# A change to a kernel

A Trainium2 kernel in raw Bass. Each change is traced through the code before it is run; then its result is given, and at the end why.

## The inputs

From the reference program:

~~~python
D_MODEL = 1024
BATCH = 1
SEQ = 4096
DEPTH = 1
DEC_BATCH = 1
DEC_SEQ = 64
PAST_LEN = 512
CHUNK = 64
GROUP_W = D_MODEL // 4
D_MIX = 4 * GROUP_W
N_SPLITS = 11
IN_COLS = N_SPLITS * GROUP_W
CONV_A_W = 3
CONV_B_W = 31
POOL_WINDOWS = (2, 4, 8, 16)
POOL_GROUPS = len(POOL_WINDOWS)
POOL_CH = GROUP_W // POOL_GROUPS
POOL_HIST = max(POOL_WINDOWS) - 1
N_MEM = 256
MEM_HEADS = 4
MEM_HEAD_DIM = GROUP_W // MEM_HEADS
EPS = 1e-6
kernel_name = 'hymba_conv_pool_memory_streaming_encoder'
_drawn_inputs = setup_inputs
def setup_inputs(seed: int = 0) -> dict:
    key = jax.random.key(seed)
    ks = jax.random.split(key, 24)
    f = jnp.float32
    nrm = lambda k, shape, scale: jax.random.normal(k, shape, f) * scale
    return {
        'x_prompt': nrm(ks[0], (BATCH, SEQ, D_MODEL), 1.0),
        'x_sample': nrm(ks[1], (DEC_BATCH, DEC_SEQ, D_MODEL), 1.0),
        'mem_prompt': nrm(ks[2], (BATCH, N_MEM, D_MODEL), 1.0),
        'state_conv_a': nrm(ks[3], (DEPTH, DEC_BATCH, CONV_A_W - 1, GROUP_W), 1.0),
        'state_conv_b': nrm(ks[4], (DEPTH, DEC_BATCH, CONV_B_W - 1, GROUP_W), 1.0),
        'state_pool': nrm(ks[5], (DEPTH, DEC_BATCH, POOL_HIST, GROUP_W), 1.0),
        'cache_mem_k': nrm(ks[6], (DEPTH, DEC_BATCH, N_MEM, MEM_HEADS, MEM_HEAD_DIM), 1.0),
        'cache_mem_v': nrm(ks[7], (DEPTH, DEC_BATCH, N_MEM, MEM_HEADS, MEM_HEAD_DIM), 1.0),
        'norm_g': 1.0 + nrm(ks[8], (DEPTH, D_MODEL), 0.05),
        'w_in': nrm(ks[9], (DEPTH, D_MODEL, IN_COLS), D_MODEL ** -0.5),
        'conv_a_w': nrm(ks[10], (DEPTH, CONV_A_W, GROUP_W), CONV_A_W ** -0.5),
        'conv_b_w': nrm(ks[11], (DEPTH, CONV_B_W, GROUP_W), CONV_B_W ** -0.5),
        'conv_b_bias': nrm(ks[12], (DEPTH, GROUP_W), 0.02),
        'ln_b_g': 1.0 + nrm(ks[13], (DEPTH, GROUP_W), 0.05),
        'ln_b_b': nrm(ks[14], (DEPTH, GROUP_W), 0.02),
        'pool_w': nrm(ks[15], (DEPTH, POOL_GROUPS, POOL_CH, POOL_CH), POOL_CH ** -0.5),
        'pool_bias': nrm(ks[16], (DEPTH, GROUP_W), 0.02),
        'pool_scale': 1.0 + nrm(ks[17], (DEPTH, GROUP_W), 0.1),
        'mem_norm_g': 1.0 + nrm(ks[18], (DEPTH, D_MODEL), 0.05),
        'w_mem_k': nrm(ks[19], (DEPTH, D_MODEL, GROUP_W), D_MODEL ** -0.5),
        'w_mem_v': nrm(ks[20], (DEPTH, D_MODEL, GROUP_W), D_MODEL ** -0.5),
        'w_out': nrm(ks[21], (DEPTH, D_MIX, D_MODEL), D_MIX ** -0.5),
        'final_norm_g': 1.0 + nrm(ks[22], (D_MODEL,), 0.05),
    }
def setup_inputs(seed=0):
    import zlib
    import numpy as np
    out = dict(_drawn_inputs(seed))
    spreads = {}
    factors = {'state_pool': 2.917,
     'conv_b_bias': 8.0,
     'ln_b_g': 5.349,
     'ln_b_b': 21.346,
     'pool_bias': 8.0,
     'state_conv_a': 2.729,
     'cache_mem_k': 3.6,
     'cache_mem_v': 2.778,
     'pool_scale': 3.488}
    for name, (base, spread) in spreads.items():
        noise = np.random.default_rng([zlib.crc32(name.encode()), seed]).standard_normal(out[name].shape)
        drawn = base * np.exp(spread * noise) if base else spread * noise
        out[name] = __import__('jax').numpy.asarray(drawn.astype(out[name].dtype))
    for name, factor in factors.items():
        out[name] = (out[name] * factor).astype(out[name].dtype)
    return out
~~~

## The kernel

This version passes the check below. Parts that the changes do not touch are left out, as marked.

~~~python
from contextlib import ExitStack
import concourse.bass as bass
from concourse import mybir
F32 = mybir.dt.float32
F32R = mybir.dt.float32r
F16 = mybir.dt.float16
BF16 = mybir.dt.bfloat16
I32 = mybir.dt.int32
ACT = mybir.ActivationFunctionType
ALU = mybir.AluOpType
AX = mybir.AxisListType
P = 128
D = 1024
KT = D // P
GW = 256
CT = GW // P
NG = 11
FT = NG * CT
SEQ, SAMPLE = 4096, 64
N = 256
CHUNKS = SEQ // N
LAST = CHUNKS - 1
TA, TB, HP = 3, 31, 15
HA, HB = TA - 1, TB - 1
HEADS, HD, NMEM = 4, 64, 256
PAIRS, MT = HEADS // 2, NMEM // P
WINDOWS = (2, 4, 8, 16)
EPS = 1e-6
HALF = 512
# ... lines 30 to 48 stand in the diff
NR = TA + TB + 5
MAGIC = 0x5F3759DF
NEWTON = 3
RSQRT = 4 + 2 * NEWTON
EXP_MASK = 0x7F800000
G_TOP, W_TOP, INV_SHIFT = 200 << 23, 205 << 23, 24 << 23
TINY = 2.0 ** -86
SCRATCH = 1024
def encoder_program(nc, x_prompt, x_sample, mem_prompt, state_conv_a, state_conv_b, state_pool,
# ... lines 58 to 62 left out
    with ctx:
        def sb(name, shape, dt=F32):
            return ctx.enter_context(nc.sbuf_tensor(name, shape, dt))
        def sem(name):
            return ctx.enter_context(nc.semaphore(name))
        w_hl = sb("w_hl", [P, 2, FT, KT, P], F16)
# ... lines 69 to 72 left out
        ring = sb("ring", [P, RING, 2, HALF], F32R)
        wo_hi, wo_lo = ring[:, :, 0], ring[:, :, 1]
        wo_split = nc.dram_tensor("wo_split", (PIECES, P, 2, HALF), F32).ap()
        h_hi = sb("h_hi", [P, KT, N], F16)
        h_lo = sb("h_lo", [P, KT, N], F16)
        y_hi = sb("y_hi", [P, KT, N], F32R)
        y_lo = sb("y_lo", [P, KT, N], F32R)
# ... lines 80 to 93 left out
        ya = sb("ya", [P, CT, N])
        yc = sb("yc", [P, CT, N])
        gate = sb("gate", [P, 3, CT, N])
# ... lines 97 to 130 left out
        sps = ctx.enter_context(nc.psum_tensor("sps", [P, 2, HALF], F32))
        qps = ctx.enter_context(nc.psum_tensor("qps", [P, 2, HALF], F32))
        ops = ctx.enter_context(nc.psum_tensor("ops", [P, HALF], F32))
        mem_t = [sps[:, 0, :], sps[:, 1, :], qps[:, 0, :], qps[:, 1, :]]
# ... lines 135 to 137 left out
            def at(self, i, k):
                return i * self.per + k
        def signal(name, per=1):
            return Signal(name, per)
        def needed(value):
            return type(value) is not int or value > 0
# ... lines 144 to 159 left out
        u_ready = signal("u_ready", len(SLOTS))
        s_ready, pt_ready, pv_ready, o_piece = signal("s_ready", 2), signal("pt_ready", 2), signal("pv_ready", 2), signal("o_piece", PIECES)
# ... lines 162 to 165 left out
        ac_ok, va_ok, conv_a, ag_ok, ya_ok = signal("ac_ok"), signal("va_ok"), signal("conv_a", 4 * CT), signal("ag_ok"), signal("ya_ok")
# ... lines 167 to 169 left out
        q_hi, q_lo, nmax_ok, exp_ok, rcp_ok, p_ok = (
            signal("q_hi"), signal("q_lo"), signal("nmax_ok", 2), signal("exp_ok", 4), signal("rcp_ok", 4), signal("p_ok", 4))
        pt_hi_ok, pt_lo_ok, xg_ok, yx_ok = signal("pt_hi_ok", 4), signal("pt_lo_ok", 4), signal("xg_ok"), signal("yx_ok")
        y_hi_ok, y_lo_ok = signal("y_hi_ok", 4), signal("y_lo_ok", 4)
        raw_in = [signal(f"raw_in{b}") for b in range(RAW)]
        wo_hi_ok, wo_lo_ok, wo_kept = signal("wo_hi_ok"), signal("wo_lo_ok"), signal("wo_kept")
        wo_in = [signal(f"wo_in{b}", 16 * PIECES // RING) for b in range(RING)]
        res_in, stored = [signal(f"res_in{t}", 16) for t in range(2)], [signal(f"stored{t}", 16) for t in range(2)]
        r_ok, o_sq, o_v, o_ok = signal("r_ok", 4), signal("o_sq", 2), signal("o_v", RSQRT + 2 * NEWTON), signal("o_ok")
        def slot(i, name):
            if type(i) is int and i == 0:
                n = FIRST.index(name)
                return n + 1, U[n % 3]
            k = SLOTS.index(name)
            if type(i) is int and i == CHUNKS:
                return NFIRST + len(SLOTS) * (CHUNKS - 1) - 2 + k + 1, U[(NFIRST - 2 + k) % 3]
            return (i - 1) * len(SLOTS) + NFIRST + k + 1, U[(NFIRST + k) % 3]
        EMPTIED = {"b_a": (sig_ok, 1), "b_v": (glu_ok, 1), "x_q": (q_lo, 1), "c_u": (cu_ok, 1),
                   "a_c": (ac_ok, 1), "a_x": (va_ok, 1), "a_b": (conv_a, 4 * CT), "a_g": (ag_ok, 1),
                   "mix": (mix_ok, 1), "b_g": (bg_ok, 1), "zf": (zt_ok, 1), "c_g": (cg_ok, 1),
                   "x_g": (xg_ok, 1), "zb": (zs_ok, 1)}
        EMPTIED |= {f"w{g}": (wscl_ok, 3 * g + 1) for g in range(NG)}
        def emptied(i, name):
            if type(i) is int and i == 0:
                n = FIRST.index(name) - 3
                if n < 0:
                    return None
                name, j = FIRST[n], 0
                if name[0] == "n":
                    name, j = "t" + name[1], 1
            else:
                k = SLOTS.index(name)
                order = SLOTS[:-2] if type(i) is int and i == CHUNKS else SLOTS
                if k >= 3:
                    name, j = SLOTS[k - 3], i + (SLOTS[k - 3] in ("t0", "t1", "t2", "t3"))
                else:
                    name = order[k - 3]
                    j = i if name[0] == "t" else i - 1
            if name[0] == "t" and name[1:].isdigit():
                return h_lo_ok.sem, h_lo_ok.at(j, int(name[1]) + 1)
            s, c = EMPTIED[name]
            return s.sem, s.at(j, c)
        def tiles(n):
            return [(t, t * P, min(P, n - t * P)) for t in range((n + P - 1) // P)]
        w_in_v = w_in[0].rearrange("(k p) (f c) -> f p k c", p=P, c=P)
        w_out_v = w_out[0].rearrange("(k p) (h c) -> h k p c", p=P, c=HALF)
        def pos(name):
            return ORDER.index(name) * CT
# ... lines 218 to 227 left out
        def _(sp):
# ... lines 229 to 249 left out
            sp.wait_ge(u_ready.sem, FIRST.index("t1") + 1)
# ... lines 251 to 255 left out
            for g in range(4):
                q = (g % 2) * HD
                sp.dma_start(ya[q:q + HD, 0, (g // 2) * P + q:(g // 2) * P + q + HD], pool_w[0, g]).then_inc(pw_in.sem, 16)
# ... lines 259 to 263 left out
            for k in range(4, KT):
                load_memory_weights(k)
            sp.wait_ge(kw_lo.sem, KT)
# ... lines 267 to 270 left out
            def store_states(k, outs):
                sp.wait_ge(st_ok.sem, 2 * k + 2)
                (a, b, c) = outs
                sp.dma_start(b[0, 0], ya[0:HB, 0, :]).then_inc(stored_st.sem, 16)
                sp.dma_start(c[0, 0], ya[0:HP, 1, :]).then_inc(stored_st.sem, 16)
                sp.dma_start(a[0, 0], yc[0:HA, 0, :]).then_inc(stored_st.sem, 16)
            def keep(q):
                sp.wait_ge(wo_lo_ok.sem, q + 1)
                sp.dma_start(wo_split[q], ring[:, q % RING].bitcast(F32)).then_inc(wo_kept.sem, 16)
            def sync_chunk(i, n, x_here, y_here, x_next, x_after):
                first = type(i) is int and i == 0
                if first:
                    sp.wait_ge(wlo_ok.sem, FT)
                for t, _, m in tiles(n):
                    if not first:
                        sp.wait_ge(stored[t].sem, stored[t].at(i, 0))
                    sp.dma_start(ob[0:m, t, :], x_here[t]).then_inc(res_in[t].sem, 16)
                if first:
# ... lines 289 to 295 stand in the diff
                        sp.dma_start(raws[q % RAW], w_out_v[half, k]).then_inc(raw_in[q % RAW].sem, 16)
# ... lines 297 to 303 stand in the diff
                        sp.dma_start(z[0:HB, 0, :], state_conv_b[0, 0]).then_inc(st_in.sem, 16)
                        sp.dma_start(z[0:HP, 1, :], state_pool[0, 0]).then_inc(st_in.sem, 16)
                        sp.dma_start(yc[0:HA, 1, :], state_conv_a[0, 0]).then_inc(st_in.sem, 16)
                    if q == 8 and x_next is not None:
                        v = NFIRST - 2 if type(i) is int and i == 0 else i * len(SLOTS) + NFIRST - 2
                        sp.wait_ge(u_ready.sem, v)
                        sp.dma_start(xb[:, :], x_next).then_inc(x_in.sem, 16)
                if first:
                    for q in range(PIECES - RAW, PIECES):
                        keep(q)
                if x_after is not None:
                    sp.wait_ge(u_ready.sem, i * len(SLOTS) + NFIRST)
                    sp.dma_start(xb[0:x_after.shape[0], :], x_after).then_inc(x_in.sem, 16)
                if type(i) is int and i >= LAST:
                    store_states(i - LAST, ((new_a_p, new_b_p, new_c_p), (new_a_s, new_b_s, new_c_s))[i - LAST])
# ... lines 319 to 321 left out
            def prompt_chunk(i, here, nxt, after):
                sync_chunk(i, N, [x_prompt[0, bass.ds(h, P), :] for h in here], [y_prompt[0, bass.ds(h, P), :] for h in here],
                           x_prompt[0, bass.ds(nxt, P), :] if nxt is not None else None,
                           x_prompt[0, bass.ds(after, P), :] if after is not None else x_sample[0] if nxt is not None else None)
            prompt_chunk(0, [0, P], N + P, 2 * N)
            sp.wait_ge(wo_kept.sem, 16 * PIECES)
            with sp.Fori(1, LAST - 1) as i:
                h0, h1, nx, af = (sp.snap(i * N + t) for t in (0, P, N + P, 2 * N))
                prompt_chunk(i, [h0, h1], nx, af)
            prompt_chunk(LAST - 1, [(LAST - 1) * N, (LAST - 1) * N + P], LAST * N + P, None)
            prompt_chunk(LAST, [LAST * N, LAST * N + P], None, None)
            sync_chunk(CHUNKS, SAMPLE, [x_sample[0, :, :]], [y_sample[0, :, :]], None, None)
            sp.wait_ge(stored_st.sem, 96)
            sp.wait_ge(kv_in.sem, 64)
            sp.wait_ge(stored[0].sem, stored[0].at(CHUNKS + 1, 0))
            sp.wait_ge(stored[1].sem, stored[1].at(CHUNKS, 0))
        @block.tensor
        def _(pe):
            def three(out, a_hi, a_lo, b_hi, b_lo, first, last):
                nc.tensor.matmul(out, a_hi, b_hi, start=first, stop=False)
                nc.tensor.matmul(out, a_hi, b_lo, start=False, stop=False)
                return nc.tensor.matmul(out, a_lo, b_hi, start=False, stop=last)
            def transposes(i, names, j, rows=xb):
                m = j[1]
                pe.wait_ge(x_scaled.sem, j[0] + 1)
                for h, name in enumerate(names):
                    free = emptied(i, name)
                    if free:
                        pe.wait_ge(*free)
                    _, bank = slot(i, name)
                    for k in range(4):
                        c = (4 * h + k) * P
                        ins = nc.tensor.transpose(bank[:, k * P:k * P + m], rows[0:m, c:c + P], ident[0:m, 0:m])
                    ins.then_inc(u_ready.sem, 1)
# ... lines 356 to 379 left out
            def scores(i, n, p):
# ... lines 381 to 387 left out
                else:
                    pe.wait_ge(exp_ok.sem, exp_ok.at(i, nt))
# ... lines 390 to 395 left out
            def probs_t(i, n, p):
# ... lines 397 to 400 left out
                else:
                    pe.wait_ge(pt_lo_ok.sem, pt_lo_ok.at(i, 2))
                pe.wait_ge(p_ok.sem, p_ok.at(i, (p + 1) * nt))
                for t, t0, m in tiles(n):
                    b = (p * nt + t) % 2
                    for h in range(2):
                        for k in range(MT):
                            ins = nc.tensor.transpose(qps[:, h, k * N + t0:k * N + t0 + m],
                                                      probs[0:m, b, h, k * P:(k + 1) * P], ident[0:m, 0:m])
                ins.then_inc(pt_ready.sem, 1)
            def attend(i, n, p):
                if p == 0:
                    if needed(yx_ok.at(i, 0)):
                        pe.wait_ge(yx_ok.sem, yx_ok.at(i, 0))
                pe.wait_ge(pt_lo_ok.sem, pt_lo_ok.at(i, 2 * p + 2))
                for h in range(2):
                    for k in range(MT):
                        v = slice(h * HD, h * HD + P)
                        ins = three(ops[:, p * N:p * N + n], v_hi[:, k, p, v], v_lo[:, k, p, v],
                                    pt_hi[:, h, k, 0:n], pt_lo[:, h, k, 0:n],
                                    (h, k) == (0, 0), (h, k) == (1, MT - 1))
                ins.then_inc(pv_ready.sem, 1)
            def mix(i, n):
                free = emptied(i, "mix")
                if free:
                    pe.wait_ge(*free)
                _, bank = slot(i, "mix")
                pe.wait_ge(d_lo.sem, d_lo.at(i, 1))
                if type(i) is int and i == 0:
                    pe.wait_ge(pw_ok.sem, 2)
                for c in range(CT):
                    ins = three(bank[:, c * N:c * N + n], pw_hi[:, c, :], pw_lo[:, c, :],
                                dq_hi[:, c, 0:n], dq_lo[:, c, 0:n], True, True)
                ins.then_inc(u_ready.sem, 1)
            def z_rows(i, n):
                free = emptied(i, "zf")
                if free:
                    pe.wait_ge(*free)
                _, bank = slot(i, "zf")
                pe.wait_ge(conv_step.sem, conv_step.at(i, 2 * TB))
                for t, t0, m in tiles(n):
                    for c in range(CT):
                        ins = nc.tensor.transpose(bank[0:m, t * GW + c * P:t * GW + (c + 1) * P],
                                                  z[:, c, t0:t0 + m], ident[:, :])
                ins.then_inc(u_ready.sem, 1)
            def z_back(i, n):
                free = emptied(i, "zb")
                if free:
                    pe.wait_ge(*free)
                _, bank = slot(i, "zb")
                pe.wait_ge(zt_ok.sem, zt_ok.at(i, 1))
                for t, t0, m in tiles(n):
                    for c in range(CT):
# ... lines 454 to 482 stand in the diff
                else:
                    pe.wait_ge(kv_in.sem, 64)
                    pe.wait_ge(yx_ok.sem, yx_ok.at(LAST, 1))
                for p in range(PAIRS):
                    for t in range(MT):
                        ins = nc.tensor.transpose(ops[:, p * NMEM + t * P:p * NMEM + (t + 1) * P],
                                                  (kv, kv_s)[k][:, t, p * P:(p + 1) * P], ident[:, :])
                ins.then_inc(ktp.sem, 1)
# ... lines 491 to 497 left out
            def memory_products():
                pe.wait_ge(mn_lo.sem, 4)
                for k in range(KT):
                    pe.wait_ge(kw_lo.sem, k + 1)
                    for t in range(MT):
                        ins = three(sps[:, t, :], y_hi[:, k, t * P:(t + 1) * P], y_lo[:, k, t * P:(t + 1) * P],
                                    wo_hi[:, k % WST, :], wo_lo[:, k % WST, :], k == 0, k == KT - 1)
                    ins.then_inc(kvp.sem, 1)
            def chunk(i, n, nxt):
                first = type(i) is int and i == 0
                def prj(name):
                    project(i, n, name)
                    g = ORDER.index(name) + AHEAD
                    if first and g < NG:
                        weight_sums(g)
                project(i, n, "b_a")
                if first:
# ... lines 515 to 518 left out
                prj("b_v")
                prj("x_q")
                if first:
                    memory_products()
                prj("c_u")
                if first:
                    keys_t(0)
# ... lines 526 to 528 left out
                prj("a_c")
                prj("a_x")
                probs_t(i, n, 0)
                scores(i, n, 1)
                prj("a_b")
                attend(i, n, 0)
                prj("a_g")
                probs_t(i, n, 1)
# ... lines 537 to 550 stand in the diff
                        ins = nc.tensor.transpose(sps[0:ln, b, off + c * P:off + (c + 1) * P],
                                                  src[:, c, n:n + ln], ident[:, :])
                ins.then_inc(stp.sem, 1)
            pe.wait_ge(ident_ok.sem, 2)
            transposes(0, ("t0", "t1"), (0, P), ob[:, 0])
            transposes(0, ("t2", "t3"), (1, P), ob[:, 1])
# ... lines 557 to 560 left out
            for c in range(CT):
                ins = nc.tensor.transpose(ops[:, c * NR:(c + 1) * NR], z[0:NR, 0, c * P:(c + 1) * P], ident[0:NR, 0:NR])
            ins.then_inc(ctr.sem, 1)
            def next_tiles(i, names=("t0", "t1", "t2", "t3")):
                return [(names[0:2], (2 * i + 4, P)), (names[2:4], (2 * i + 5, P))]
            chunk(0, N, next_tiles(0, ("n0", "n1", "n2", "n3")))
            with pe.Fori(1, LAST) as i:
                chunk(i, N, next_tiles(i))
            chunk(LAST, N, [(("t0", "t1"), (2 * LAST + 4, SAMPLE))])
            pe.wait_ge(r_ok.sem, r_ok.at(LAST, 2))
# ... lines 571 to 573 left out
            for c in range(CT):
                nc.tensor.transpose(ops[:, c * P:c * P + HB], z[0:HB, 0, c * P:(c + 1) * P], ident[0:HB, 0:HB])
                nc.tensor.transpose(ops[:, c * P + 32:c * P + 32 + HP], z[0:HP, 1, c * P:(c + 1) * P], ident[0:HP, 0:HP])
                ins = nc.tensor.transpose(ops[:, c * P + 64:c * P + 64 + HA], yc[0:HA, 1, c * P:(c + 1) * P], ident[0:HA, 0:HA])
            ins.then_inc(stp.sem, 1)
            pe.wait_ge(v_l.sem, 2)
            pe.wait_ge(hist_ok.sem, hist_ok.at(CHUNKS, 3))
            chunk(CHUNKS, SAMPLE, [])
            pe.wait_ge(r_ok.sem, r_ok.at(CHUNKS, 2))
            states_out(SAMPLE)
        @block.scalar
        def _(act):
            def at(i, name):
                n, bank = slot(i, name)
                act.wait_ge(u_ready.sem, n)
                return bank[:, :].rearrange("p (c n) -> p c n", c=CT)
# ... lines 590 to 609 left out
            def piece_hi(q):
                act.wait_ge(raw_in[q % RAW].sem, 16 * (q // RAW + 1))
                if q >= RING:
                    act.wait_ge(o_piece.sem, q - RING + 1)
                    act.wait_ge(wo_kept.sem, 16 * (q - RING + 1))
                nc.scalar.activation(wo_hi[:, q % RING, :], raws[q % RAW], ACT.Copy).then_inc(wo_hi_ok.sem, 1)
# ... lines 616 to 627 left out
            def exps(i, n, p):
                nt = len(tiles(n))
                for t, t0, m in tiles(n):
# ... lines 631 to 646 left out
                    ins.then_inc(exp_ok.sem, 1)
            def probs_hi(i, n, p):
                act.wait_ge(pt_ready.sem, pt_ready.at(i, p + 1))
                if needed(pv_ready.at(i, p)):
                    act.wait_ge(pv_ready.sem, pv_ready.at(i, p))
# ... lines 652 to 654 left out
            def y_high(i, n, k, src, s):
                act.wait_ge(s.sem, s.at(i, 1))
                nc.scalar.activation(y_hi[:, k:k + CT, 0:n], src, ACT.Copy).then_inc(y_hi_ok.sem, 1)
            def keys_values_hi(k):
                act.wait_ge(ktp.sem, k + 1)
                if k == 1:
                    act.wait_ge(pv_ready.sem, pv_ready.at(LAST, 2))
# ... lines 662 to 670 left out
            def states_ok(k):
                act.wait_ge(stp.sem, 2 * k + 1)
                nc.scalar.activation(ya[0:HB, 0, :], sps[0:HB, 0, 0:GW], ACT.Copy)
                nc.scalar.activation(ya[0:HP, 1, :], sps[0:HP, 0, GW:2 * GW], ACT.Copy).then_inc(st_ok.sem, 1)
                nc.scalar.activation(yc[0:HA, 0, :], sps[0:HA, 1, 0:GW], ACT.Copy).then_inc(st_ok.sem, 1)
            def memory_hi(t):
                for h in range(2):
                    src = mem_t[2 * t + h].rearrange("p (k c) -> p k c", k=4)
                    act.wait_ge(mt_ready.sem, 2 * t + h + 1)
                    nc.scalar.activation(y_hi[:, 4 * h:4 * h + 4, t * P:(t + 1) * P], src, ACT.Copy).then_inc(mn_hi.sem, 1)
            def kw(k):
# ... lines 682 to 685 left out
                nc.scalar.activation(wo_hi[:, k % WST, :], raw[:, b, :], ACT.Copy).then_inc(kw_hi.sem, 1)
            def chunk(i, n, nxt):
                first = type(i) is int and i == 0
# ... lines 689 to 693 left out
                if needed(y_lo_ok.at(i, 0)):
                    act.wait_ge(y_lo_ok.sem, y_lo_ok.at(i, 0))
                if type(i) is int and i == CHUNKS:
                    act.wait_ge(v_l.sem, 2)
                scaled_out(i, n, "b_a", gate[:, 0, :, 0:n], ACT.Sigmoid, sig_ok)
                prepare(0)
                if first:
# ... lines 701 to 705 left out
                if nxt:
                    squares(nxt[0][1], nxt[0][3], i)
                scaled_out(i, n, "x_q", dq_hi[:, :, 0:n], ACT.Copy, q_hi)
                prepare(2)
                if first:
                    for k in range(4, KT):
                        kw(k)
                    act.wait_ge(pw_in.sem, 64)
                    nc.scalar.activation(pw_hi[:, :, :], ya[:, 0, :].rearrange("p (c m) -> p c m", c=CT), ACT.Copy).then_inc(pw_ok.sem, 1)
                    act.wait_ge(kvp.sem, KT)
                    nc.scalar.activation(kv[:, :, :], sps[:, :, :], ACT.Copy).then_inc(kv_ok.sem, 2)
# ... lines 717 to 719 left out
                scaled_out(i, n, "c_u", cu[:, :, HP:HP + n], ACT.Copy, cu_ok)
                prepare(3)
                if first:
                    keys_values_hi(0)
                exps(i, n, 0)
                scaled_out(i, n, "a_c", gate[:, 1, :, 0:n], ACT.Copy, ac_ok)
# ... lines 726 to 733 left out
                scaled_out(i, n, "a_g", gate[:, 2, :, 0:n], ACT.Silu, ag_ok)
# ... lines 735 to 738 left out
                u = at(i, "mix")
# ... lines 740 to 744 left out
                scaled_out(i, n, "b_g", gate[:, 0, :, 0:n], ACT.Silu, bg_ok)
                y_high(i, n, 0, ya[:, :, 0:n], ya_ok)
                act.wait_ge(va_ok.sem, va_ok.at(i, 1))
                scaled_out(i, n, "c_g", gate[:, 1, :, 0:n], ACT.Silu, cg_ok)
                if first:
                    for q in range(RAW):
                        piece_hi(q)
# ... lines 752 to 757 stand in the diff
                                               scale=cst[:, c, R_LNG:R_LNG + 1], bias=cst[:, c, R_LNB:R_LNB + 1])
                ins.then_inc(zs_ok.sem, 1)
                if nxt:
# ... lines 761 to 767 stand in the diff
                if first:
                    for q in range(KT + 2, PIECES):
                        piece_hi(q)
                if type(i) is int and i == LAST:
                    keys_values_hi(1)
                if len(nxt) > 1:
                    rows_hi(i, nxt[1][0], *nxt[1][1:])
# ... lines 775 to 778 left out
                for t, _, m in tiles(n):
                    if needed(o_sq.at(i, t)):
                        act.wait_ge(o_sq.sem, o_sq.at(i, t))
                    if nxt:
                        act.wait_ge(x_sq.sem, nxt[-1][1] + 1)
                    nc.scalar.activation(junk[0:m, :], ob[0:m, t, :], ACT.Square,
                                         accum_out=O_SQ[0:m, t:t + 1]).then_inc(o_sq.sem, 1)
                if type(i) is int and i >= LAST:
                    states_ok(i - LAST)
# ... lines 788 to 793 left out
            rows_hi(0, ("t0", "t1"), 0, 0, P)
            w_squares(1)
            rows_hi(0, ("t2", "t3"), 1, 1, P)
            w_high(0)
            act.wait_ge(ctr.sem, 1)
            nc.scalar.activation(cst[:, :, :], ops[:, 0:CT * NR].rearrange("p (c r) -> p c r", c=CT), ACT.Copy).then_inc(cev.sem, 1)
# ... lines 800 to 804 left out
            def next_tiles(i, names=("t0", "t1", "t2", "t3")):
                return [(names[0:2], 2 * i + 4, 0, P), (names[2:4], 2 * i + 5, 1, P)]
            chunk(0, N, next_tiles(0, ("n0", "n1", "n2", "n3")))
            with act.Fori(1, LAST) as i:
                chunk(i, N, next_tiles(i))
            chunk(LAST, N, [(("t0", "t1"), 2 * LAST + 4, 0, SAMPLE)])
            chunk(CHUNKS, SAMPLE, [])
        @block.vector
        def _(dve):
            def at(i, name):
                n, bank = slot(i, name)
                dve.wait_ge(u_ready.sem, n)
                return bank[:, :].rearrange("p (c n) -> p c n", c=CT)
            def rsqrt(s, i, k, sq, v, w, y, mul, add=EPS):
                if needed(s.at(i, k)):
                    dve.wait_ge(s.sem, s.at(i, k))
                nc.vector.tensor_scalar(w, sq, mul, add, ALU.mult, ALU.add).then_inc(s.sem, 1)
                nc.vector.tensor_scalar(v, sq, -0.5 * mul, -0.5 * add, ALU.mult, ALU.add).then_inc(s.sem, 1)
# ... lines 823 to 825 left out
                nc.vector.tensor_scalar(y.bitcast(I32), y.bitcast(I32), -1.0, float(MAGIC), ALU.mult, ALU.add).then_inc(s.sem, 1)
                cols = y.shape[1]
                for r in range(2 * NEWTON):
                    for c in range(cols):
                        e = slice(c, c + 1)
                        dve.wait_ge(s.sem, s.at(i, k + 4 + max(0, (r - 1) * cols + c + 1)))
                        if r % 2 == 0:
                            nc.vector.scalar_tensor_tensor(w[:, e], y[:, e], v[:, e], y[:, e], ALU.mult, ALU.mult).then_inc(s.sem, 1)
                        else:
                            nc.vector.scalar_tensor_tensor(y[:, e], w[:, e], 1.5, y[:, e], ALU.add, ALU.mult).then_inc(s.sem, 1)
# ... lines 836 to 840 left out
            def rows_scale(j, m, gain=gx, rows=xb):
                dve.wait_ge(x_v.sem, RSQRT * (j + 1))
                nc.vector.scalar_tensor_tensor(rows[0:m, :], rows[0:m, :], X_Y[0:m, 0:1], gain[0:m, :],
                                               ALU.mult, ALU.mult).then_inc(x_scaled.sem, 1)
# ... lines 845 to 851 left out
            def piece_lo(q):
                dve.wait_ge(wo_hi_ok.sem, q + 1)
                nc.vector.tensor_tensor(wo_lo[:, q % RING, :], raws[q % RAW],
                                        wo_hi[:, q % RING, :].bitcast(F32), ALU.subtract).then_inc(wo_lo_ok.sem, 1)
            def gain_scale():
# ... lines 857 to 860 left out
                nc.vector.tensor_scalar(G_SCL.bitcast(I32), G_EXP.bitcast(I32), -1.0, float(G_TOP), ALU.mult, ALU.add).then_inc(gx_ok.sem, 1)
                nc.vector.tensor_scalar(G_INV.bitcast(I32), G_EXP.bitcast(I32), 1.0, -float(INV_SHIFT), ALU.mult, ALU.add).then_inc(gx_ok.sem, 1)
                dve.wait_ge(gx_ok.sem, 3)
                nc.vector.tensor_scalar(gx[:, :], gx[:, :], G_SCL, None, ALU.mult).then_inc(gx_ok.sem, 1)
                dve.wait_ge(gx_ok.sem, 4)
            def w_scale(g):
# ... lines 867 to 872 left out
                nc.vector.tensor_scalar(w_scl[:, o].bitcast(I32), w_exp[:, o].bitcast(I32), -1.0, float(W_TOP),
                                        ALU.mult, ALU.add).then_inc(wscl_ok.sem, 1)
                nc.vector.tensor_scalar(inv[:, o].bitcast(I32), w_exp[:, o].bitcast(I32), 1.0, G_INV.bitcast(I32),
                                        ALU.mult, ALU.add).then_inc(wscl_ok.sem, 1)
            def w_low(g):
                dve.wait_ge(wscl_ok.sem, 3 * g + 3)
                for j in (CT * g, CT * g + 1):
# ... lines 880 to 882 left out
                    nc.vector.scalar_tensor_tensor(w_lo[:, j].rearrange("p k c -> p (k c)"), w_flat(j), w_scl[:, j:j + 1],
                                                   w_hi[:, j].rearrange("p k c -> p (k c)"),
                                                   ALU.mult, ALU.subtract).then_inc(wlo_ok.sem, 1)
# ... lines 886 to 904 left out
            def softmax_norm(i, n, p):
                nt = len(tiles(n))
                for t, t0, m in tiles(n):
                    s = p * nt + t
                    dve.wait_ge(exp_ok.sem, exp_ok.at(i, s + 1))
# ... lines 910 to 917 left out
            def probs_lo(i, n, p):
                for h in range(2):
                    dve.wait_ge(pt_hi_ok.sem, pt_hi_ok.at(i, 2 * p + h + 1))
                    src = qps[:, h, :].rearrange("p (k n) -> p k n", k=MT)[:, :, 0:n]
                    nc.vector.tensor_tensor(pt_lo[:, h, :, 0:n], src, pt_hi[:, h, :, 0:n].bitcast(F32), ALU.subtract).then_inc(pt_lo_ok.sem, 1)
            def memory_lo(t):
                for h in range(2):
# ... lines 925 to 927 left out
                    nc.vector.tensor_tensor(y_lo[o], src, y_hi[o].bitcast(F32), ALU.subtract).then_inc(mn_lo.sem, 1)
            def kw(k):
                b = k % 4
                dve.wait_ge(kw_hi.sem, k + 1)
                nc.vector.tensor_tensor(wo_lo[:, k % WST, :], raw[:, b, :],
                                        wo_hi[:, k % WST, :].bitcast(F32), ALU.subtract).then_inc(kw_lo.sem, 1)
            def chunk(i, n, nxt):
                first = type(i) is int and i == 0
# ... lines 936 to 964 left out
                if needed(y_lo_ok.at(i, 0)):
                    dve.wait_ge(y_lo_ok.sem, y_lo_ok.at(i, 0))
# ... lines 967 to 1001 left out
                for c in range(CT):
                    for h in range(2):
                        r = slice(h * HD, (h + 1) * HD)
                        sums = (sa[r, c, S2:S2 + n], sb_[r, c, S4:S4 + n])[h]
                        ins = nc.vector.scalar_tensor_tensor(yc[r, c, 0:n], sums, 1.0 / WINDOWS[2 * c + h],
                                                             cu[r, c, HP:HP + n], ALU.mult, ALU.subtract)
# ... lines 1008 to 1010 left out
                u = at(i, "a_x")
                for c in range(CT):
                    f = pos("a_x") + c
                    ins = nc.vector.scalar_tensor_tensor(va[:, c, HA:HA + n], u[:, c, 0:n], inv[:, f:f + 1],
                                                         gate[:, 1, c, 0:n], ALU.mult, ALU.mult)
# ... lines 1016 to 1025 left out
                if needed(y_lo_ok.at(i, 0)):
                    dve.wait_ge(y_lo_ok.sem, y_lo_ok.at(i, 0))
                if first:
                    dve.wait_ge(pw_ok.sem, 2)
                for k in range(TA):
                    for c in range(CT):
                        w = cst[:, c, R_AW + k:R_AW + k + 1]
                        if k == 0:
                            ins = nc.vector.tensor_scalar(ya[:, c, 0:n], va[:, c, k:k + n], w, None, ALU.mult)
                        else:
                            dve.wait_ge(conv_a.sem, conv_a.at(i, 2 * (k - 1) + c + 1))
                            ins = nc.vector.scalar_tensor_tensor(ya[:, c, 0:n], va[:, c, k:k + n], w, ya[:, c, 0:n],
                                                                 ALU.mult, ALU.add)
                        ins.then_inc(conv_a.sem, 1)
                taps(i, n, 21, 22)
                u = at(i, "a_b")
                for c in range(CT):
                    f = pos("a_b") + c
                    dve.wait_ge(conv_a.sem, conv_a.at(i, 2 * (TA - 1) + c + 1))
                    nc.vector.scalar_tensor_tensor(ya[:, c, 0:n], u[:, c, 0:n], inv[:, f:f + 1],
                                                   ya[:, c, 0:n], ALU.mult, ALU.mult).then_inc(conv_a.sem, 1)
                prepare(6)
                taps(i, n, 22, 25)
                probs_lo(i, n, 1)
# ... lines 1050 to 1055 stand in the diff
                dve.wait_ge(u_ready.sem, n_zf)
                for t, _, m in tiles(n):
# ... lines 1058 to 1066 stand in the diff
                dve.wait_ge(bn_s.sem, bn_s.at(i, 2))
                m0 = min(n, P)
                rsqrt(ln_v, i, 0, mv[0:m0, 0:nt, 1], L_V[0:m0, 0:nt], L_SH[0:m0, 0:nt], L_Y[0:m0, 0:nt], 1.0)
                dve.wait_ge(ln_v.sem, ln_v.at(i, 4 + 2 * NEWTON * nt))
                for t, _, m in tiles(n):
# ... lines 1072 to 1091 stand in the diff
                    rows_scale(nxt[1][0], nxt[1][2])
                if first:
                    for q in range(KT + 3, KT + 5):
                        piece_lo(q)
                add_half(i, n, 0)
                if first:
                    for q in range(KT + 5, PIECES):
                        piece_lo(q)
                if type(i) is int and i == LAST:
                    keys_values_lo(1)
                if len(nxt) > 1:
                    rows_lo(i, nxt[1][4], nxt[1][1], 1, nxt[1][2])
                add_half(i, n, 1)
            def normalise(i, n):
                nt, m0 = len(tiles(n)), min(n, P)
                dve.wait_ge(o_sq.sem, o_sq.at(i, nt))
                if needed(o_ok.at(i, 0)):
                    dve.wait_ge(o_ok.sem, o_ok.at(i, 0))
                rsqrt(o_v, i, 0, O_SQ[0:m0, 0:nt], O_V[0:m0, 0:nt], O_SH[0:m0, 0:nt], O_Y[0:m0, 0:nt], 1.0 / D)
                dve.wait_ge(gf_in.sem, 16)
                dve.wait_ge(o_v.sem, o_v.at(i, 4 + 2 * NEWTON * nt))
                for t, _, m in tiles(n):
                    ins = nc.vector.scalar_tensor_tensor(ob[0:m, t, :], ob[0:m, t, :], O_Y[0:m, t:t + 1], gf[0:m, :],
                                                         ALU.mult, ALU.mult)
# ... lines 1116 to 1122 stand in the diff
                    c = slice(half * HALF, (half + 1) * HALF)
                    nc.vector.tensor_tensor(ob[0:m, t, c], banks[0:m, t, :], ob[0:m, t, c], ALU.add).then_inc(r_ok.sem, 1)
            def keys_values_lo(k):
                dve.wait_ge(kt_h.sem, k + 1)
                nc.vector.scalar_tensor_tensor(kt_lo[:, :, :], ops[:, :].rearrange("p (a m) -> p a m", a=PAIRS),
                                               HD ** -0.5, kt_hi[:, :, :].bitcast(F32), ALU.mult, ALU.subtract).then_inc(kt_l.sem, 1)
# ... lines 1129 to 1136 left out
            nc.vector.memset(ya[:, 0, :], 0.0).then_inc(zero_ok.sem, 1)
# ... lines 1138 to 1142 left out
            for c in range(CT):
                for h in range(2):
                    r = slice(h * HD, (h + 1) * HD)
                    ins = nc.vector.tensor_scalar(ramp[r, c, :], ramp[r, c, :], float(WINDOWS[2 * c + h]),
                                                  1.0 / WINDOWS[2 * c + h], ALU.min, ALU.mult)
# ... lines 1148 to 1155 left out
            rows_lo(0, ("t0", "t1"), 0, 0, P)
            w_scale(0)
            rows_lo(0, ("t2", "t3"), 2, 1, P)
# ... lines 1159 to 1161 left out
            nc.vector.tensor_tensor(pbs[:, :], cst[:, :, R_PB], cst[:, :, R_PS], ALU.mult).then_inc(consts_ok.sem, 1)
# ... lines 1163 to 1169 left out
            def next_tiles(i, names=("t0", "t1", "t2", "t3")):
                return [(2 * i + 4, 4 * i + 4, P, 0, names[0:2]), (2 * i + 5, 4 * i + 6, P, 1, names[2:4])]
            chunk(0, N, next_tiles(0, ("n0", "n1", "n2", "n3")))
            with dve.Fori(1, LAST) as i:
                chunk(i, N, next_tiles(i))
            chunk(LAST, N, [(2 * LAST + 4, 4 * LAST + 4, SAMPLE, 0, ("t0", "t1"))])
# ... lines 1176 to 1181 left out
            dve.wait_ge(hist_ok.sem, hist_ok.at(CHUNKS, 3))
# ... lines 1183 to 1186 left out
        def _(pool):
            def y_low(i, n, k, src, a):
                pool.wait_ge(y_hi_ok.sem, y_hi_ok.at(i, a + 1))
                nc.gpsimd.tensor_tensor(y_lo[:, k:k + CT, 0:n], src, y_hi[:, k:k + CT, 0:n].bitcast(F32),
                                        ALU.subtract).then_inc(y_lo_ok.sem, 1)
            def chunk(i, n):
                first = type(i) is int and i == 0
# ... lines 1194 to 1201 left out
                last = nc.gpsimd.tensor_tensor(sb_[r, 1, S4:S4 + n], sa[r, 1, S2:S2 + n], sa[r, 1, S2 - 8:S2 + n - 8], ALU.add)
                if first:
# ... lines 1204 to 1206 left out
                    last = nc.gpsimd.tensor_tensor(sb_[r, :, S4:S4 + 16], sb_[r, :, S4:S4 + 16], ramp[r], ALU.mult)
# ... lines 1208 to 1212 left out
                nc.gpsimd.tensor_tensor(yc[:, :, 0:n], yc[:, :, 0:n], gate[:, 1, :, 0:n], ALU.mult).then_inc(yc_ok.sem, 1)
# ... lines 1214 to 1251 left out
~~~

## The check

Each version is built for the chip and then run in the instruction-level simulator with its race detector on. The run must end, and the outputs must be finite and agree with the reference within bounds. A version can fail by a data race, a semaphore race, a deadlock, NaN or inf, wrong values, a read of memory that it has not written, or a refusal by the build. The simulator fills memory that was never written with NaN and refuses most reads of bytes that still belong to an earlier tile. The race detector takes semaphore waits and drains, with what follows from them, as order. Queue order serves between TensorE's matmuls and transposes, except in the row-tile case below; on another engine it does not order a compute instruction's write after an earlier compute instruction's read, whatever the distance. It also counts as data races, when nothing orders them, two engines on one PSUM bank and 32-partition quadrant, reads included; two matmuls from different row tiles of one tiling mode into one bank and quadrant; and two Pool instructions in which different Q7 cores both read or both write the same 16 partitions, the cores being counted from each operand's start partition. A wait on an engine's compute instruction covers its earlier compute instructions. Most reads of SBUF or PSUM bytes last written under another tensor's name are refused, padding included.

## Change 1, to the kernel above

~~~diff
--- before.py
+++ after.py
@@ -30,19 +30,21 @@
 SPLIT = {"a_b": 0, "a_c": 1, "a_x": 2, "a_g": 3, "b_v": 4, "b_a": 5, "b_g": 6, "c_u": 7, "c_g": 8,
          "x_q": 9, "x_g": 10}
 ORDER = ["b_a", "b_v", "x_q", "c_u", "a_c", "a_x", "a_b", "a_g", "b_g", "c_g", "x_g"]
-SLOTS = ["b_a", "b_v", "x_q", "c_u", "a_c", "a_x", "a_b", "a_g", "mix", "b_g", "zf", "c_g", "x_g",
-         "zb", "t0", "t1", "t2", "t3"]
+SLOTS = ["b_a", "b_v", "x_q", "c_u", "a_c", "a_x", "a_b", "a_g", "mix", "b_g", "c_g", "x_g", "zf",
+         "t0", "t1", "zb", "t2", "t3"]
 AHEAD = 3
 FIRST = ["t0", "t1", "t2", "t3", "w0", "w1"]
 for _n, _g in enumerate(ORDER):
-    FIRST += {"b_g": ["mix"], "c_g": ["zf"]}.get(_g, []) + [_g]
+    FIRST += {"b_g": ["mix"]}.get(_g, []) + [_g]
     FIRST += [f"w{AHEAD - 1}"] if _n == 0 else []
     FIRST += [f"w{_n + AHEAD}"] if _n + AHEAD < NG else []
-FIRST += ["zb", "n0", "n1", "n2", "n3"]
+FIRST += ["zf", "n0", "n1", "zb", "n2", "n3"]
 NFIRST = len(FIRST)
 Y_ORDER = [0, 4, 6, 2]
-K_ORDER = [k + c for k in Y_ORDER for c in range(CT)]
 PIECES = 2 * KT
+PIECE = [(half, k + c) for group in (Y_ORDER[:-1], Y_ORDER[-1:]) for half in range(2) for k in group for c in range(CT)]
+HALF_AT = [[q for q in range(PIECES) if PIECE[q][0] == half] for half in range(2)]
+Z_AT, T_AT = 6, 13
 RAW, WST, RING = 4, 4, 8
 R_AW, R_BW = 0, TA
 R_BIAS, R_LNG, R_LNB, R_PB, R_PS = range(TA + TB, TA + TB + 5)
@@ -289,7 +291,7 @@
                     sp.wait_ge(pt_ready.sem, 2)
                     sp.wait_ge(d_ok.sem, 1)
                 for q in range(PIECES):
-                    half, k = q // KT, K_ORDER[q % KT]
+                    half, k = PIECE[q]
                     if first:
                         if q >= RAW:
                             keep(q - RAW)
@@ -297,7 +299,7 @@
                     else:
                         sp.wait_ge(o_piece.sem, o_piece.at(i, q - RING + 1))
                         sp.dma_start(ring[:, q % RING].bitcast(F32), wo_split[q]).then_inc(wo_in[q % RING].sem, 16)
-                    if type(i) is int and i == LAST and q == KT:
+                    if type(i) is int and i == LAST and q == PIECES - 3:
                         sp.wait_ge(y_lo_ok.sem, y_lo_ok.at(LAST, 4))
                         for src, off in ((cache_mem_k, 0), (cache_mem_v, GW)):
                             sp.dma_start(kv_s[:, :, off:off + GW], src[0, 0].rearrange("(t p) h d -> p t (h d)", p=P)).then_inc(kv_in.sem, 16)
@@ -454,29 +456,28 @@
                         ins = nc.tensor.transpose(bank[:, c * N + t0:c * N + t0 + m],
                                                   zt[0:m, t, c * P:(c + 1) * P], ident[0:m, 0:m])
                 ins.then_inc(u_ready.sem, 1)
-            def out_half(i, n, half, nxt=None):
-                banks = sps if half == 0 else qps
-                if half == 0:
-                    pe.wait_ge(exp_ok.sem, exp_ok.at(i, 4 if n == N else 2))
-                else:
-                    pe.wait_ge(pt_lo_ok.sem, pt_lo_ok.at(i, 4))
-                for a in range(KT):
-                    q = half * KT + a
-                    if half == 0 and a % CT == 0:
-                        pe.wait_ge(y_lo_ok.sem, y_lo_ok.at(i, a // CT + 1))
-                    k, s = K_ORDER[a], q % RING
+            def out_project(i, n, nxt=None):
+                pe.wait_ge(exp_ok.sem, exp_ok.at(i, 4 if n == N else 2))
+                pe.wait_ge(pt_lo_ok.sem, pt_lo_ok.at(i, 4))
+                for q in range(PIECES):
+                    half, k = PIECE[q]
+                    s = q % RING
+                    if q == Z_AT:
+                        z_back(i, n)
+                    if q == T_AT and nxt:
+                        transposes(i, *nxt)
+                    if k % CT == 0:
+                        pe.wait_ge(y_lo_ok.sem, y_lo_ok.at(i, Y_ORDER.index(k) + 1))
                     if type(i) is int and i == 0:
                         pe.wait_ge(wo_lo_ok.sem, q + 1)
                     else:
                         pe.wait_ge(wo_in[s].sem, wo_in[s].at(i - 1, 16 * (q // RING + 1)))
                     for t, t0, m in tiles(n):
-                        ins = three(banks[0:m, t, :], y_hi[:, k, t0:t0 + m], y_lo[:, k, t0:t0 + m],
-                                    wo_hi[:, s, :], wo_lo[:, s, :], a == 0, a == KT - 1)
+                        ins = three((sps, qps)[half][0:m, t, :], y_hi[:, k, t0:t0 + m], y_lo[:, k, t0:t0 + m],
+                                    wo_hi[:, s, :], wo_lo[:, s, :], q == HALF_AT[half][0], q == HALF_AT[half][-1])
                     ins.then_inc(o_piece.sem, 1)
-                    if half == 1 and a == 5 and type(i) is int and i == LAST:
-                        keys_t(1)
-                    if nxt and a == 5:
-                        transposes(i, *nxt)
+                if type(i) is int and i == LAST:
+                    keys_t(1)
             def keys_t(k):
                 if k == 0:
                     pe.wait_ge(kv_ok.sem, 2)
@@ -537,14 +538,12 @@
                 mix(i, n)
                 prj("b_g")
                 attend(i, n, 1)
-                z_rows(i, n)
                 prj("c_g")
                 prj("x_g")
-                z_back(i, n)
+                z_rows(i, n)
                 if nxt:
                     transposes(i, *nxt[0])
-                out_half(i, n, 0)
-                out_half(i, n, 1, nxt[1] if len(nxt) > 1 else None)
+                out_project(i, n, nxt[1] if len(nxt) > 1 else None)
             def states_out(n):
                 for src, ln, b, off in ((glu, HB, 0, 0), (cu, HP, 0, GW), (va, HA, 1, 0)):
                     for c in range(CT):
@@ -752,6 +751,9 @@
                 scaled_out(i, n, "x_g", gate[:, 2, :, 0:n], ACT.Silu, xg_ok)
                 y_high(i, n, 4, yc[:, :, 0:n], yc_ok)
                 y_high(i, n, 6, gate[:, 2, :, 0:n], yx_ok)
+                if first:
+                    for q in range(RAW, RING):
+                        piece_hi(q)
                 u = at(i, "zb")
                 for c in range(CT):
                     ins = nc.scalar.activation(z[:, c, 0:n], u[:, c, 0:n], ACT.Silu,
@@ -761,7 +763,7 @@
                     rows_hi(i, nxt[0][0], *nxt[0][1:])
                 y_high(i, n, 2, z[:, :, 0:n], yb_ok)
                 if first:
-                    for q in range(RAW, KT + 2):
+                    for q in range(RING, KT + 2):
                         piece_hi(q)
                 if len(nxt) > 1:
                     squares(nxt[1][1], nxt[1][3], i)
@@ -1050,6 +1052,12 @@
                 taps(i, n, 25, TB)
                 prepare(7)
                 prepare(8)
+                dve.wait_ge(ag_ok.sem, ag_ok.at(i, 1))
+                dve.wait_ge(conv_a.sem, conv_a.at(i, 4 * CT))
+                nc.vector.tensor_tensor(ya[:, :, 0:n], ya[:, :, 0:n], gate[:, 2, :, 0:n], ALU.mult).then_inc(ya_ok.sem, 1)
+                if first:
+                    for q in range(RAW):
+                        piece_lo(q)
                 if needed(zt_ok.at(i, 0)):
                     dve.wait_ge(zt_ok.sem, zt_ok.at(i, 0))
                 n_zf, bank = slot(i, "zf")
@@ -1058,9 +1066,6 @@
                     ins = nc.vector.bn_stats(bn6[0:m, t, :], bank[0:m, t * GW:(t + 1) * GW])
                 ins.then_inc(bn_s.sem, 1)
                 dve.wait_ge(bn_s.sem, bn_s.at(i, 1))
-                dve.wait_ge(ag_ok.sem, ag_ok.at(i, 1))
-                dve.wait_ge(conv_a.sem, conv_a.at(i, 4 * CT))
-                nc.vector.tensor_tensor(ya[:, :, 0:n], ya[:, :, 0:n], gate[:, 2, :, 0:n], ALU.mult).then_inc(ya_ok.sem, 1)
                 for t, _, m in tiles(n):
                     ins = nc.vector.bn_aggr(mv[0:m, t, :], bn6[0:m, t, :])
                 ins.then_inc(bn_s.sem, 1)
@@ -1072,20 +1077,20 @@
                     ins = nc.vector.tensor_scalar(zt[0:m, t, :], bank[0:m, t * GW:(t + 1) * GW], mv[0:m, t, 0:1],
                                                   L_Y[0:m, t:t + 1], ALU.subtract, ALU.mult)
                 ins.then_inc(zt_ok.sem, 1)
-                if first:
-                    for q in range(RAW):
-                        piece_lo(q)
                 dve.wait_ge(xg_ok.sem, xg_ok.at(i, 1))
                 dve.wait_ge(pv_ready.sem, pv_ready.at(i, 2))
                 nc.vector.tensor_tensor(gate[:, 2, :, 0:n], ops[:, :].rearrange("p (c n) -> p c n", c=CT)[:, :, 0:n],
                                         gate[:, 2, :, 0:n], ALU.mult).then_inc(yx_ok.sem, 1)
+                if first:
+                    for q in range(RAW, RING):
+                        piece_lo(q)
                 dve.wait_ge(zs_ok.sem, zs_ok.at(i, 1))
                 dve.wait_ge(bg_ok.sem, bg_ok.at(i, 1))
                 nc.vector.tensor_tensor(z[:, :, 0:n], z[:, :, 0:n], gate[:, 0, :, 0:n], ALU.mult).then_inc(yb_ok.sem, 1)
                 if nxt:
                     rows_lo(i, nxt[0][4], nxt[0][1], 0, nxt[0][2])
                 if first:
-                    for q in range(RAW, KT + 3):
+                    for q in range(RING, KT + 3):
                         piece_lo(q)
                 if len(nxt) > 1:
                     rows_rms(nxt[1][0], nxt[1][2])
@@ -1116,7 +1121,7 @@
                 ins.then_inc(o_ok.sem, 1)
             def add_half(i, n, half):
                 banks = sps if half == 0 else qps
-                dve.wait_ge(o_piece.sem, o_piece.at(i, (half + 1) * KT))
+                dve.wait_ge(o_piece.sem, o_piece.at(i, HALF_AT[half][-1] + 1))
                 for t, _, m in tiles(n):
                     if half == 0:
                         dve.wait_ge(res_in[t].sem, res_in[t].at(i, 16))
~~~

### Trace

1. The diff, hunk by hunk.
 - Constants: `SLOTS` now ends `c_g, x_g, zf, t0, t1, zb, t2, t3`. `FIRST` ends `zf, n0, n1, zb, n2, n3`. `K_ORDER` goes; `PIECE`, `HALF_AT`, `Z_AT` and `T_AT` come. These set the banks `U` and the counts of `u_ready`.
 - SP: the piece order comes from `PIECE`, and the `kv_s` load moves from `q == KT` to `q == PIECES - 3`.
 - PE: `out_half` twice becomes one `out_project`, with `z_back` at q 6, the second `transposes` at q 13 and `keys_t(1)` at the end (`sps`, `qps`, `ops`, `o_piece`).
 - PE chunk: `z_rows` follows `prj("x_g")`.
 - ACT: `piece_hi` 4..7 move before `zb`, and the later range starts at 8.
 - DVE: the `ya` product and `piece_lo` 0..3 move before the `zf` statistics, and `piece_lo` 4..7 go after `yx_ok`.
 - `add_half` waits for `HALF_AT[half][-1] + 1`.

2. `PIECE` by hand. The group [0,4,6] gives q 0..5 as half 0 with k = 0,1,4,5,6,7, and q 6..11 as half 1 with the same k. The group [2] gives q 12,13 as half 0 and q 14,15 as half 1, with k = 2,3. So `HALF_AT[0]` is 0..5,12,13 and `HALF_AT[1]` is 6..11,14,15. Each of the 16 (half, k) pairs occurs once.

3. Does an open accumulation lose its sum? Half 0 starts at q 0 and stops at q 13; half 1 starts at q 6 and stops at q 15. Half 0 is in `sps`, half 1 in `qps`, and each row tile t has its own 2 KiB bank (512 fp32). The Trainium skill's PSUM page says a first matmul clears bits over its own bank and quadrants only, so half 1's start does not touch half 0's banks. `z_back` and the transposes write banks of `U`. `add_half` 0 waits for 14 pieces and `add_half` 1 for 16, each half's last piece. Sound.

4. Length of `FIRST`: 6, plus 11 names, plus mix, plus w2, plus w3..w10, is 27; then zf, n0, n1, zb, n2, n3 make `NFIRST` = 33. Before, zf stood inside the loop and the tail had five names, also 33. Indices are x_g 26, zf 27, n0 28, n1 29, zb 30, n2 31, n3 32.

5. Chunk 0 on PE emits x_g, zf, n0/n1, zb (q 6), n2/n3 (q 13): the same order as `FIRST`. `emptied(0, "n2")` names n0, turned into t0 with j = 1, so it waits for h_lo of chunk 1's first tile. Is that a cycle? DVE does `rows_lo(i, nxt[0]...)` after `yb_ok`, which needs `zs_ok`, which needs zb at q 6. Nothing there needs q 13, since both `add_half` calls come later. No cycle here.

6. Pieces in chunk 0. ACT's `piece_hi` 4 needs a raw slot, which SP loads after `keep(0)`, which needs `wo_lo_ok` 1; DVE issues `piece_lo` 0..3 before it waits for zf, and ACT issues `piece_hi` 0..3 before `x_g`. `piece_hi` 8 needs `o_piece` 1, made by PE at q 0. SP's wait at q 8 for `u_ready` 31 is now the zb count, past n1 at 30, so `xb` is still read out first. PE reaches z_back at q 6 with pieces 0..5, which do not need piece 9. Closed.

7. Middle chunk, i = 2: PE emits b_a..x_g, zf, t0, t1, zb, t2, t3, eighteen increments in the order of `SLOTS`. `b_a` of the next chunk waits on `order[-3]`, which is zb with j = i-1, i.e. `zs_ok`; banks 30 % 3 and 33 % 3 are both 0. This agrees.

8. Chunk LAST (15): `nxt` holds only (t0, t1), so t2 and t3 are missing at the tail. Increments reach 33 + 18·15 − 2 = 301. zb sits at k = 15, after t0 and t1, which are emitted here, so its count is right. `keys_t(1)` at the end waits for `kv_in` 64; SP loads `kv_s` at q 13 after `y_lo_ok` of four groups, which needs no later PE piece. Closed.

9. Chunk CHUNKS (16): PE runs `chunk(CHUNKS, SAMPLE, [])`. With `nxt` empty, `if nxt: transposes(i, *nxt[0])` is skipped, and `out_project` receives None. The increments are b_a 302 through x_g 313 (k 0..11), zf 314 and zb 315. No t0 or t1 comes between zf and zb. Is that what readers expect? `slot` for `i == CHUNKS` returns `NFIRST + len(SLOTS) * (CHUNKS - 1) - 2 + k + 1`, which is 301 + k + 1. For zf, k = 12 gives 314, right. For zb, k is now 15 and gives 317. With the old `SLOTS`, zb was k = 13 and gave 315, matching.

10. Does any other increment fill the gap? After this chunk PE runs `states_out`, which increments `stp` only. The printed `u_ready` increments come from transposes, mix, z_rows and z_back; projections make one per name. In this last chunk nothing is left after zb, so `u_ready` stops at 315.

11. Who waits? ACT: `u = at(i, "zb")`, whose `at` does `act.wait_ge(u_ready.sem, n)` with n = 317. It never passes, so `zs_ok` for the sample is never raised, DVE stops on `zs_ok.at(i, 1)`, `yb_ok` and the fourth `y_lo_ok` never come, and PE stops at q 12 on `y_lo_ok.at(16, 4)`. SP stops before the state stores, waiting for `st_ok`. PE's own `z_back` is not stuck: `emptied` names zf and waits for `zt_ok`, and the bank computed from k = 15 is the same on both sides.

12. Anything met earlier? The moved `ya` product still follows its `ag_ok` and `conv_a` waits. `yx_ok` still precedes `y_high` 6. No race or build refusal shows in the printed lines; the layout is unchanged. The finding in steps 9 to 11 holds on every schedule: the sample chunk's zb wait asks for 317 while the increments end at 315. The forecast is a hang in the last chunk.

Verdict before the run: it deadlocks (chance of passing: 3 in 100).

### Result

The version deadlocked.

~~~text
DeadlockException: Deadlock detected!
simulate(): machine quiescent with 18 timeline(s) still parked — deadlock:
  Core 0: DVE waits for PE, PE waits for DVE.
  The program has branches, so an instruction said to be still to come may never run.
  Core 0: DVE is stuck at I-4926 (EventSemaphore, just before kernel.py:1129): o_piece (Sem165) is 13 and must be >= 14. PE I-1365 (Matmult, kernel.py:345) would add 1, but comes 5 instructions after I-1360, where PE is stuck; 50 more instructions would add to it.
  Core 0: PE is stuck at I-1360 (Matmult, kernel.py:343): wo_lo_ok (Sem206) is 13 and must be >= 14. DVE I-4931 (TensorTensor, kernel.py:856) would add 1, but comes 3 instructions after I-4926, where DVE is stuck; 2 more instruct
~~~

## Trying a fix

DVE is stuck before `o_piece` 14, which stands at 13; PE is stuck on `wo_lo_ok` 14, also at 13. The message is cut at its end. These are chunk 0's pieces: DVE issues `piece_lo` up to `KT + 4` = 12, then `add_half(i, n, 0)` waits for `HALF_AT[0][-1] + 1` = 14, so for q 13. PE needs `piece_lo(13)` for q 13, and DVE issues that only after `add_half` 0. The changed wait in `add_half` set it off; the old 8 was within reach. Waiting for less would read an unfinished sum, so piece 13 must be split first. The same repair must supply the sample's count: steps 9 to 11 hold, `zb` asks for 317 of 315. `slot` and `emptied` need the order without t0 to t3.

~~~diff
--- before.py
+++ after.py
@@ -185,4 +185,5 @@
             k = SLOTS.index(name)
             if type(i) is int and i == CHUNKS:
+                k = [s for s in SLOTS if s[0] != "t"].index(name)
                 return NFIRST + len(SLOTS) * (CHUNKS - 1) - 2 + k + 1, U[(NFIRST - 2 + k) % 3]
             return (i - 1) * len(SLOTS) + NFIRST + k + 1, U[(NFIRST + k) % 3]
@@ -201,8 +202,10 @@
                     name, j = "t" + name[1], 1
             else:
-                k = SLOTS.index(name)
-                order = SLOTS[:-2] if type(i) is int and i == CHUNKS else SLOTS
+                tail = type(i) is int and i == CHUNKS
+                here = [s for s in SLOTS if s[0] != "t"] if tail else SLOTS
+                k = here.index(name)
+                order = SLOTS[:-2] if tail else SLOTS
                 if k >= 3:
-                    name, j = SLOTS[k - 3], i + (SLOTS[k - 3] in ("t0", "t1", "t2", "t3"))
+                    name, j = here[k - 3], i + (here[k - 3] in ("t0", "t1", "t2", "t3"))
                 else:
                     name = order[k - 3]
@@ -1097,9 +1100,9 @@
                     rows_scale(nxt[1][0], nxt[1][2])
                 if first:
-                    for q in range(KT + 3, KT + 5):
+                    for q in range(KT + 3, HALF_AT[0][-1] + 1):
                         piece_lo(q)
                 add_half(i, n, 0)
                 if first:
-                    for q in range(KT + 5, PIECES):
+                    for q in range(HALF_AT[0][-1] + 1, PIECES):
                         piece_lo(q)
                 if type(i) is int and i == LAST:
~~~

`piece_lo(13)` needs `piece_hi(13)`, whose waits ask for `o_piece` 6, six kept pieces and a raw slot freed by `keep(9)`; none needs `add_half`. PE then passes q 13, and DVE goes on to 14 and 15. In the sample chunk `zb` takes count 315 and the bank after `zf`, last used by `c_g`, for which `emptied` now waits. The risk left is an ordering in left-out lines that relied on the old order; it weighs little. Chance of passing: 80 in 100.

The patched version passed the check.

The run confirms that chunk 0 gets past q 13 and that the sample chunk ends. The patched version was not run on a chip. The patch cures both faults and gives up no part of the change: only piece 13's split moves ahead of `add_half` 0. The `slot` and `emptied` edits were tested together, so neither is proven alone; `z_back` keeps its own wait for `zt_ok`.

## Why change 1 failed

The rule, from code and message, is that an in-order queue cannot wait for something that depends on its own later instruction. Before change 1 the same `piece_lo` order was safe because half 0 was q 0..7 and the wait asked for only `KT` = 8 pieces. The Trainium skill calls VectorE strict FIFO, so the same waits would hang a chip (not run).

For the sample's `zb`, a wait cannot ask for more increments than its semaphore will get. The old `SLOTS` had `zb` ahead of t0 to t3, so its index was right without them.

The trace in hindsight. The outcome was reached by a wrong cause. Steps 9 to 11 decided it with the sample chunk's `zb` wait of 317 against increments ending at 315. Those numbers recount correctly, and the fault is real by the code, but no run showed it, because the hang in chunk 0 comes first. The patched version lacks it: the index in `SLOTS` without t0 to t3 is 13, hence 315.

Step 3 found the 14-piece wait but called it "Sound" without tracing who supplies piece 13.

Step 6, "Closed", is false for chunk 0's pieces: it stopped short of `piece_lo` 13..15, which followed `add_half` 0.

Step 12, "a hang in the last chunk", is false: the run hangs in chunk 0.

To carry over. When a change reorders work that engines hand to each other, recompute the count that each wait asks for. Check that the semaphore will reach that count, and that whatever the waiting engine must itself supply for it, directly or through another engine, is issued before the wait.
